# A change to a kernel

A Trainium2 kernel in Tile. Each change is traced through the code before it is run; then its result is given, and at the end why.

## The inputs

From the reference program:

~~~python
D_MODEL = 1024
BATCH = 1
SEQ = 256
DEPTH = 2
N_HEADS = 16
HEAD_DIM = D_MODEL // N_HEADS
N_MIXERS = 2
GRID_W = 64
NA_ROWS = 8
NA_COLS = 16
DIL_GROUPS = ((128, 1), (512, 4), (2048, 16))
N_GROUPS = len(DIL_GROUPS)
BAND_BLOCK = 128
D_FF = -(-8 * D_MODEL // (3 * 256)) * 256
RMS_EPS = 1e-6
NEG_INF = -1e30
N_A_LAYERS = (DEPTH + 1) // 2
N_B_LAYERS = DEPTH // 2
MEM_LEN = 256
EPS = 1e-6
N_NORMS = 8
D_FF_2 = 2816
RW_HEADS = 8
RW_HEAD_DIM = 64
RW_WIDTH = RW_HEADS * RW_HEAD_DIM
RW_DECAY_RANK = 64
RW_AAA_RANK = 64
RW_GATE_RANK = 128
RW_LN_EPS = 64e-5
RW_SIZES = (RW_WIDTH, RW_WIDTH, RW_WIDTH, RW_DECAY_RANK, RW_AAA_RANK, RW_GATE_RANK)
RW_IN = 3 * RW_WIDTH + RW_DECAY_RANK + RW_AAA_RANK + RW_GATE_RANK
RT_HEADS = 4
RT_KEY_DIM = 128
RT_VAL_DIM = 128
RT_WIDTH = RT_HEADS * RT_VAL_DIM
RT_CHUNK = 128
RT_ROPE_BASE = 10000.0
RT_SIZES = (RT_HEADS * RT_KEY_DIM, RT_HEADS * RT_KEY_DIM, RT_WIDTH, RT_WIDTH)
RT_IN = 2 * RT_HEADS * RT_KEY_DIM + 2 * RT_WIDTH
def setup_inputs(seed=0):
    out = dict(first_inputs(seed))
    for name, value in second_inputs(seed + 1).items():
        if name != "x":
            out[name + "_2"] = value
    return out
def setup_inputs(seed=0):
    import zlib
    import numpy as np
    out = dict(_drawn_inputs(seed))
    spreads = {}
    factors = {'mem_norm_g_2': 3.376,
     'rw_w2_2': 3.726,
     'rw_a0_2': 3.626,
     'rw_k_k_2': 2.827,
     'rw_ln_g_2': 6.831,
     'rw_ln_b_2': 6.542,
     'rt_gn_g_2': 6.495,
     'rt_gn_b_2': 6.355,
     'dsa_q_norm_g_2': 6.546,
     'dsa_kv_norm_g_2': 8.0,
     'sc_conv_b_2': 55.553}
    for name, (base, spread) in spreads.items():
        noise = np.random.default_rng([zlib.crc32(name.encode()), seed]).standard_normal(out[name].shape)
        drawn = base * np.exp(spread * noise) if base else spread * noise
        out[name] = __import__('jax').numpy.asarray(drawn.astype(out[name].dtype))
    for name, factor in factors.items():
        out[name] = (out[name] * factor).astype(out[name].dtype)
    return out
~~~

## The kernel

This version passes the check below. Parts that the changes do not touch are left out, as marked.

~~~python
from contextlib import ExitStack
import numpy as np
import concourse.bass as bass
import concourse.tile as tile
from concourse import mybir
from concourse.masks import make_identity
F32 = mybir.dt.float32
F32R = mybir.dt.float32r
BF16 = mybir.dt.bfloat16
AF = mybir.ActivationFunctionType
ALU = mybir.AluOpType
AX = mybir.AxisListType
PSUM = bass.MemoryType.PSUM
P = 128
D = 1024
S = 256
NT = S // P
KT = D // P
FF = 2816
WC = 1024
# ... lines 21 to 28 stand in the diff
def first(f):
    def g(self, *a, **k):
        with self.tc.high_priority():
            return f(self, *a, **k)
# ... lines 33 to 36 left out
class Net:
    def __init__(self, ctx, tc, inputs, arrays):
# ... lines 39 to 42 left out
        self.cst = ent(tc.tile_pool(name="cst", bufs=1))
        self.xp = ent(tc.tile_pool(name="xp", bufs=1))
        self.np_ = ent(tc.tile_pool(name="np", bufs=2))
        self.ap = ent(tc.tile_pool(name="sb", bufs=2))
        self.dr = ent(tc.tile_pool(name="dr", bufs=1, space=bass.MemoryType.DRAM))
        self.ps = ent(tc.tile_pool(name="ps", bufs=2, space=PSUM))
        nc = self.nc
        self.ident = self.cst.tile([P, P], F32, name="ident")
        make_identity(nc, self.ident)
# ... lines 52 to 59 left out
    def t(self, name, *dims, dt=F32):
        n = int(np.prod(dims))
        tag, size, bufs = next(z for z in SLOTS if n <= z[1])
        v = self.ap.tile([P, size], dt, tag=tag, name=name, bufs=bufs)[:, :n]
        if len(dims) == 1:
            return v
        ax = "abcd"[:len(dims)]
        return v.rearrange(f"p ({' '.join(ax)}) -> p {' '.join(ax)}", **dict(zip(ax, dims)))
    def pt(self, tag, name, *dims):
        return self.ps.tile([P, *dims], F32, tag=tag, name=name, bufs=4 if tag == "acc" else 2)
# ... lines 70 to 76 left out
    def blocks(self, name, ws):
        ch, n = [], []
        for w in ws:
            nk = max(i for i in (1, 2, 4, 8) if i * w.shape[1] <= WC)
            ch.append([pk(w, k, nk, slice(0, w.shape[1])) for k in range(0, KT, nk)])
            n.append((w.shape[1], nk))
        it = iter(self.stream(name, sum(ch, [])))
        return [[(next(it), cols, nk) for _ in c] for c, (cols, nk) in zip(ch, n)]
    def split(self, src, cols=D, kt=1):
        nc = self.nc
        n = kt * cols
        raw, h, l = (self.ap.tile([P, WC], dt, tag=t, name=t, bufs=WBUFS[t])[:, :n] for t, dt in (("wr", F32), ("wh", F32R), ("wl", F32R)))
        nc.sync.dma_start(raw, src)
        self.split_to(h, l, raw)
        return (h.rearrange("p (k c) -> p k c", k=kt), l.rearrange("p (k c) -> p k c", k=kt))
    def split_to(self, a, b, src):
        self.nc.scalar.activation(a, src, AF.Copy)
        self.nc.vector.tensor_sub(b, src, a.bitcast(F32))
    def mm3(self, ps, xh, xl, wh, wl, start, stop):
        t = self.nc.tensor
        t.matmul(ps, xh, wh, start=start, stop=False)
        t.matmul(ps, xh, wl, start=False, stop=False)
        t.matmul(ps, xl, wh, start=False, stop=stop)
# ... lines 100 to 112 left out
    def table(self, src, name, *dims):
        t = self.t(name, *dims)
        self.nc.sync.dma_start(t, src)
        return t
    def rstd(self, ss, n, eps, scale=1.0):
# ... lines 118 to 126 left out
    def squares(self, src):
        ss = self.np_.tile([P, 2], F32, tag="ss", name="ss", bufs=6)
# ... lines 129 to 133 left out
    def post_norm(self, tt, acc, gb, scale):
        nc = self.nc
        ss = self.squares(lambda n: acc[n])
        hg = []
        for n in range(2):
            t = self.np_.tile([P, 512], F32, tag="hg", name="hg", bufs=3)
            nc.vector.tensor_mul(t, acc[n], gb[:, n * 512:(n + 1) * 512])
            hg.append(t)
        r = self.rstd(ss, D, EPS, scale)
        for n in range(2):
            xs = self.x[tt][:, n * 512:(n + 1) * 512]
            nc.vector.scalar_tensor_tensor(xs, hg[n], r, xs, op0=ALU.mult, op1=ALU.add)
    def xhalf(self, tt, x=None):
        x = (x or self.x)[tt]
        return lambda n: x[:, n * 512:(n + 1) * 512]
    @first
    def pre_norm(self, tt, gcol, x=None):
        nc = self.nc
        for n in range(2):
            tp = self.pt("tr", "tp", 4, P)
# ... lines 154 to 161 left out
    def pre_norm_full(self, tt, gcol):
        nc = self.nc
        r = self.rstd(self.squares(self.xhalf(tt)), D, EPS)
        dg = self.np_.tile([P, P], F32, tag="dg", name="dg")
        nc.vector.tensor_scalar_mul(dg, self.ident, r)
        for n in range(2):
            tp = self.pt("tr", "tp", 4, P)
            for k in range(4):
                nc.tensor.matmul(tp[:, k, :], self.x[tt][:, (4 * n + k) * P:(4 * n + k + 1) * P], dg, start=True, stop=True)
            t = self.np_.tile([P, 4, P], F32, tag="xg", name="xg")
            nc.vector.tensor_mul(t, tp, gcol[:, 4 * n:4 * n + 4].unsqueeze(2).to_broadcast([P, 4, P]))
            k, c = slice(4 * n, 4 * n + 4), slice(tt * P, tt * P + P)
            self.split_to(self.xh[:, k, c], self.xl[:, k, c], t)
# ... lines 175 to 178 left out
    def rows(self, rs):
        nc = self.nc
        ps = self.pt("tr", "rbp", S)
        for tt in range(NT):
            dg = self.np_.tile([P, P], F32, tag="dg", name="dg")
            nc.vector.tensor_scalar_mul(dg, self.ident, rs[tt])
            nc.tensor.matmul(ps[:, tt * P:(tt + 1) * P], self.ones, dg, start=True, stop=True)
        t = self.t("rb", S)
        nc.scalar.copy(t, ps)
        return t
    def proj_tok(self, w, c0, cn, x=None, skew=False):
        xh, xl = x or (self.xh, self.xl)
        ps = [self.pt("mm", "pt", 512)[:, :cn] for tt in range(NT)]
        nk = w[0][0].shape[1]
        for tt, i in [(t, i) for t in range(NT) for i in range(len(w))] if skew else [(t, i) for i in range(len(w)) for t in range(NT)]:
# ... lines 194 to 199 left out
    def proj_feat(self, w, c0, cn=P, nkt=KT, x=None):
        ps = self.pt("mm", "pf", S)[:cn, :]
        xh, xl = x or (self.xh, self.xl)
        k = 0
        for wh, wl in w:
            for j in range(wh.shape[1]):
                self.mm3(ps, wh[:, j, c0:c0 + cn], wl[:, j, c0:c0 + cn], xh[:, k, :], xl[:, k, :],
                         k == 0, k == nkt - 1)
                k += 1
        return ps
    def tail(self, part, done, early=1, beside=iter(())):
        for tt, k in [(0, 0), (0, 1)] + [(1, k) for k in range(early)] + [(0, 2), (0, 3)]:
            for n in range(2):
                part(k, tt, n)
            next(beside, None)
        done(0)
        for n in range(2):
# ... lines 217 to 223 stand in the diff
        self.out_begun = True
        ws = {}
        def part(i, tt, n):
            t, c, k = slice(tt * P, tt * P + P), slice(n * 512, n * 512 + 512), order[i]
            self.mm3(acc[tt][n], oh[k // 4][:, k % 4, t], ol[k // 4][:, k % 4, t], ws[i][0][:, 0, c], ws[i][1][:, 0, c],
                     i == 0, i == nkt - 1)
        for i in range(nkt):
            ws[i] = self.split(wo[order[i]])
            if i < nkt - 4:
                for tt in range(NT):
                    for n in range(2):
                        part(i, tt, n)
                    next(beside, None)
# ... lines 237 to 243 stand in the diff
            oh = self.ap.tile([P, KT, S], F32R, tag="UV", name="oh", bufs=1)
            r = [[oh[:, 0:4], oh[:, 4:8]]] + r
        return r
    def softmax(self, s, sums):
        nc = self.nc
        rv = self.np_.tile([P, 1], F32, tag="rv", name="rv", bufs=4)
        nc.vector.reciprocal(rv, sums)
        nc.vector.tensor_scalar_mul(s, s, rv)
    def col(self, name):
        return self.np_.tile([P, 1], F32, tag=name, name=name, bufs=6)
    def ph_na(self):
# ... lines 255 to 258 left out
        wo = self.stream("na_o", [pk(inp["na_w_o"][0], i, 1, slice(0, D)) for i in range(8)])
# ... lines 260 to 265 left out
        bias = []
        for tt in range(NT):
            q, k = slice(tt * P, tt * P + P), slice(96 * tt, 96 * tt + 160)
            bias.append(full[:, r[None, k] - r[q, None] + 7, c[q, None], c[None, k]])
        bias = self.dram("na_bias", np.stack(bias, axis=2).reshape(8, 2, P, 320).transpose(0, 2, 1, 3))
        xn = self.dram("x_na", inp["x"][0][NA_ORDER])
        xn = [self.table(xn[tt * P:tt * P + P], "mx", D) for tt in range(NT)]
# ... lines 273 to 275 left out
        oh, ol = self.heads_out(True)
        v = [self.t("v", D) for tt in range(NT)]
        for g in range(2):
            ws = [self.split(*c) for c in wv[g]]
            for tt, ps in enumerate(self.proj_tok(ws, 0, 512, skew=g == 0)):
                nc.scalar.mul(v[tt][:, 512 * g:512 * g + 512], ps, rs[tt])
        self.load_x()
        gb = self.bcast_gain(self.dram("na_gpost", inp["norm_mix_post"][0]))
# ... lines 284 to 287 left out
        work = []
        for j in range(8):
            bt = self.table(bias[j], "bt", 2, 320)
            ws = [self.split(*c) for c in wqk[j]]
            q, k = self.t("q", S), self.t("k", S)
            for t, c, f in ((q, 0, rb8), (k, P, rb)):
                nc.vector.tensor_mul(t, self.proj_feat(ws, c), f)
                for z in work:
                    next(z, None)
            work = work[-1:] + [self.na_heads(j, v, q, k, bt, oh[j // 4][:, j % 4, :], ol[j // 4][:, j % 4, :])]
        for z in work:
            next(z, None)
        self.out_proj(wo, oh, ol, gb, 1.0, beside=work[1])
    def na_heads(self, j, v, q, k, bt, oh, ol):
        nc = self.nc
        ss, pts = {}, []
        for tt in range(NT):
            w = slice(96 * tt, 96 * tt + 160)
            for hh in range(2):
                r = slice(64 * hh, 64 * hh + 64)
                sp = self.pt("acc", "sp", 160)
# ... lines 309 to 311 left out
                sums, nmx = self.col("sums"), self.col("nmx")
# ... lines 313 to 316 left out
        for hh in range(2):
# ... lines 318 to 324 left out
        ot = self.pt("acc" if j < 7 else "mm", "ot", S)
        for kk in range(2):
# ... lines 327 to 332 left out
    def ph_dil(self):
# ... lines 334 to 337 left out
        wo = self.stream("dil_o", [pk(inp["dil_w_o"][0], i, 1, slice(0, D)) for i in range(8)])
# ... lines 339 to 342 left out
        neg = np.float32(-1e30)
        half = lambda g, b: slice(256 + 64 * ((g - 1) ^ b), 320 + 64 * ((g - 1) ^ b))
        for tt in range(NT):
# ... lines 346 to 355 left out
        bias = self.dram("dil_bias", tb)
# ... lines 357 to 362 left out
        for tt in range(NT):
            nc.sync.dma_start(self.x[tt], xd[tt * P:tt * P + P])
        oh, ol = self.heads_out(True)
        work = iter(())
        for j in range(8):
            if j % 2 == 0:
                v = [self.t("v", 3, 256) for tt in range(NT)]
                for i in range(2):
                    ws = [self.split(*c) for c in wv[j + i]]
# ... lines 372 to 384 left out
            for g in range(3):
                ws = [self.split(*c) for c in wqk[3 * j + g]]
# ... lines 387 to 391 left out
            work = self.dil_heads(j, v, q, k, bt, half, oh[j // 4][:, j % 4, :], ol[j // 4][:, j % 4, :])
        next(work)
        gb = self.bcast_gain(self.dram("dil_gpost", inp["norm_mix_post"][1]))
        self.out_proj(wo, oh, ol, gb, 1.0, beside=work)
    def dil_heads(self, j, v, q, k, bt, half, oh, ol):
        nc = self.nc
        ss, pts = {}, {}
        for tt in range(NT):
            tr = slice(tt * P, tt * P + P)
            sp = [self.pt("acc", "sp", 384) for hh in range(2)]
# ... lines 402 to 410 left out
            for hh in range(2):
                s = ss[hh, tt] = self.t("s", 384)
                sums, nmx = self.col("sums"), self.col("nmx")
# ... lines 414 to 418 left out
        for tt in range(NT):
# ... lines 420 to 426 left out
        ot = self.pt("acc" if j < 7 else "mm", "ot", S)
        for tt in range(NT):
# ... lines 429 to 438 left out
    def ffn(self, name, wg, wu, wd, gpre, gpost, scale):
# ... lines 440 to 446 left out
        acc = [[self.pt("acc", "acc", 512) for n in range(2)] for tt in range(NT)]
        hT, ws = {}, {}
# ... lines 449 to 457 left out
        def turn(i, hs):
            hh, hl = hT[i] = [self.t(n, 2, S, dt=F32R) for n in ("hh", "hl")]
            for tt in range(NT):
                t = slice(tt * P, tt * P + P)
                tp = self.pt("tr", "tp", 2, P)
                for k in range(2):
                    nc.tensor.transpose(tp[:, k, :], hs[tt][:, k * P:(k + 1) * P], self.ident)
                self.split_to(hh[:, :, t], hl[:, :, t], tp)
                yield
# ... lines 467 to 481 left out
        gb = self.bcast_gain(self.dram(name + "_gpost", gpost))
# ... lines 483 to 485 left out
    def mem_norm(self):
# ... lines 487 to 490 left out
        for tt in range(NT):
            m = self.table(mem[tt * P:(tt + 1) * P, :], "mx", D)
            ss = self.squares(lambda n: m[:, 512 * n:512 * n + 512])
            nc.vector.tensor_scalar_mul(m, m, self.rstd(ss, D, EPS))
            for n in range(2):
                tp = self.pt("tr", "tp", 4, P)
# ... lines 497 to 508 left out
            kv = self.ap.tile([P, 2, D], F32, tag="UV", name="kv", bufs=1)
# ... lines 510 to 528 left out
        for _ in range(steps):
            next(self.mem[l], None)
    def xattn(self, l):
# ... lines 532 to 534 left out
        wo = self.stream(f"xo{l}", [pk(inp["xa_wo_2"][l], c, 1, slice(0, D)) for c in range(4)])
# ... lines 536 to 540 left out
        gb = self.bcast_gain(self.dram(f"x{l}_gpost", ng[5]))
        oh, ol = ([self.t(n, 4, S, dt=F32R)] for n in ("oh", "ol"))
        rb = self.rows(rs)
        nc.vector.tensor_scalar_mul(rb, rb, 128.0 ** -0.5)
        work = []
        for h in range(4):
            if h % 2 == 0:
                ws = [self.split(*c) for c in wq[h // 2]]
# ... lines 549 to 552 left out
            work = work[-2:] + [self.xa_head(h, q, k, v, oh[0], ol[0])]
        for z in work:
            next(z, None)
        last = (next(z, None) for z in (work[1], work[2], work[2]))
        self.out_proj(wo, oh, ol, gb, 1.0, beside=last, early=1)
    def xa_head(self, h, q, k, v, oh, ol):
        nc = self.nc
        ss = []
        for tt in range(NT):
            sp = self.pt("acc", "sp", S)
            nc.tensor.matmul(sp, q[:, tt * P:(tt + 1) * P], k[:, h, :], start=True, stop=True)
            sums, nmx = self.col("sums"), self.col("nmx")
# ... lines 565 to 570 left out
        pt = self.pt("tr", "ptp", 2, S)
        for tt in range(NT):
            for kk in range(2):
                nc.tensor.transpose(pt[:, kk, tt * P:(tt + 1) * P], ss[tt][:, kk * P:(kk + 1) * P], self.ident)
        pts = self.t("pts", 2, S)
        nc.scalar.copy(pts, pt)
        yield
        ot = self.pt("acc" if h < 2 else "mm", "ot", S)
        for kk in range(2):
            nc.tensor.matmul(ot, v[:, kk, P * h:P * h + P], pts[:, kk, :], start=kk == 0, stop=kk == 1)
        self.split_to(oh[:, h, :], ol[:, h, :], ot)
# ... lines 582 to 585 left out
    def ph_ev(self):
# ... lines 587 to 594 left out
        wb = self.blocks("ev_in", [np.concatenate([w[:, a:a + n] for a, n in c], axis=1) for c in cols])
        wo = self.stream("ev_o", [pk(inp["ev_w_out_2"][0], i, 1, slice(0, D)) for i in range(8)])
        col = lambda a: a.reshape(-1, P).T
        pf = self.dram("ev_pf", np.concatenate([col(inp[n][0]) for n in (
# ... lines 599 to 613 left out
        acc = lambda name, *dims: self.pt("acc", name, *dims)
        pft = self.small(pf, "pft", 50)
        self.new_xT()
        for tt in range(NT):
# ... lines 618 to 620 left out
        w2t = self.table(w2a, "w2t", 512)
        mskt = self.table(msk, "mskt", P)
        rstt = self.table(rst, "rstt", S)
        neg = self.np_.tile([P, 22], F32, name="neg", bufs=1)
        nc.vector.tensor_scalar(neg[:, 0:14], mu, -1.0, 1.0, ALU.mult, ALU.add)
        nc.vector.tensor_scalar_mul(neg[:, 14:18], k_k, -1.0)
        nc.vector.tensor_scalar(neg[:, 18:22], k_a, -1.0, 1.0, ALU.mult, ALU.add)
        def mix(ps, i, out):
# ... lines 629 to 635 stand in the diff
        mix(self.proj_feat(ws, 0), 12, wa)
        mix(self.proj_feat(ws, P), 13, sgx)
        nc.scalar.activation(sgx, sgx, AF.Sigmoid)
        nc.scalar.activation(wa[0:64, :], wa[0:64, :], AF.Tanh)
        cs, av = self.t("cs", 4, S), self.t("av", 4, S)
        for j in range(4):
            f = slice(P * j, P * j + P)
            ps = acc("zps", S)
            nc.tensor.matmul(ps, w2t[0:64, f], wa[0:64, :], start=True, stop=True)
            sg = self.t("sg", S)
            nc.scalar.activation(sg, ps, AF.Sigmoid, bias=w0[:, j:j + 1])
            nc.vector.tensor_tensor_scan(cs[:, j, :], rstt, sg, 0.0, op0=ALU.mult, op1=ALU.add)
            ps = acc("aps", S)
            nc.tensor.matmul(ps, w2t[64:128, f], wa[64:128, :], start=True, stop=True)
            nc.scalar.activation(av[:, j, :], ps, AF.Sigmoid, bias=a0[:, j:j + 1])
        ar, bkT = [], []
        UV = self.ap.tile([P, 4, 512], F32, tag="UV", name="UV", bufs=1)
        A = self.ap.tile([P, 4, 8, P], F32, tag="A", name="A", bufs=1)
# ... lines 654 to 667 stand in the diff
            nc.scalar.activation(Pi, cs[:, j, :], AF.Exp, scale=C)
# ... lines 669 to 674 stand in the diff
            nc.vector.tensor_scalar_max(ssm, ss, 1e-24)
            nc.vector.reciprocal(ssm, ssm)
            nk = self.t("nk", S)
            nc.scalar.mul(nk, k, neg[:, 14 + j:15 + j])
            ar.append(self.t("ar", 4, 2, 64))
            nc.vector.tensor_mul(ar[j][:, :, 0, :], c4(nk), Pp[:, :, 0:64])
            nc.vector.tensor_mul(ar[j][:, :, 1, :], c4(r), Pp[:, :, 1:65])
# ... lines 682 to 685 left out
            nc.vector.tensor_mul(bk[:, :, 0, :], c4(nk), c4(ssm))
            ka = self.t("ka", S)
            nc.scalar.activation(ka, av[:, j, :], AF.Identity, scale=one(k_a), bias=neg[:, 18 + j:19 + j])
# ... lines 689 to 694 stand in the diff
            nc.scalar.activation(bv[:, j, :], bv[:, j, :], AF.Identity, bias=one(ln_b))
            for hh in range(2):
                ps = acc("Aps", 4, P)
                q = slice(64 * hh, 64 * hh + 64)
                for c in range(4):
                    nc.tensor.matmul(ps[:, c, :], bk[q, c].rearrange("p a b -> p (a b)"),
                                     ar[j][q, c].rearrange("p a b -> p (a b)"), start=True, stop=True)
                nc.vector.tensor_mul(A[:, :, 2 * j + hh, :], ps, mskt[:, None, :].to_broadcast([P, 4, P]))
            tp = self.pt("tr", "bktp", 4, P)
            for c in range(4):
                nc.tensor.transpose(tp[:, c, :], bk[:, c].rearrange("p a b -> p (a b)"), self.ident)
            bkT.append(self.t("bkT", 4, P))
            nc.scalar.copy(bkT[j], tp)
            tp = self.pt("tr", "vtp", NT, P)
            for tt in range(NT):
# ... lines 710 to 726 stand in the diff
            b = slice(32 * q, 32 * q + 32)
            nc.gpsimd.memset(Th[64 * q:64 * q + 64].rearrange("p i j -> p (i j)")[:, 16 * q::33], 1.0)
            nc.vector.transpose(Aw[b], Av[b, :, b].rearrange("p h t -> p t h"))
            nc.scalar.copy(Aw[64 + 32 * q:96 + 32 * q], Aw[b])
        for u in range(31):
# ... lines 732 to 742 stand in the diff
        for q in range(2):
            b = slice(32 * q, 32 * q + 32)
# ... lines 745 to 751 stand in the diff
            ps = self.pt("acc", "G1ps", 16, 32)
            for hc in range(16):
                nc.tensor.matmul(ps[32:64, hc, :], Av[0:32, 16 * hf + hc, 32:64], T1[:, :, 16 * hf + hc], start=True, stop=True)
            nc.scalar.copy(G1[32:64, 16 * hf:16 * hf + 16, :], ps[32:64])
        yield
        for hf in range(2):
            ps = self.pt("acc", "T21ps", 16, 32)
            for hc in range(16):
                n = 16 * hf + hc
                nc.tensor.matmul(ps[0:32, hc, :], G1[32:64, n, :], Av[32:64, n, 32:64], start=True, stop=True)
            nc.scalar.copy(Av[0:32, 16 * hf:16 * hf + 16, 32:64], ps[0:32])
# ... lines 763 to 790 stand in the diff
                for h, j, q, f in hs:
                    nc.tensor.matmul(sp[q, j, :], bkT[j][:, c, q], UV[:, c, f], start=True, stop=True)
                Sn = self.t("St", 4, 64)
                pc = PC[:, :, c:c + 1].to_broadcast([P, 4, 64])
                if c:
                    nc.vector.tensor_add(Sn, sp, St)
# ... lines 797 to 802 stand in the diff
            for h, j, q, f in hs:
                even = c and h % 2 == 0
                nc.tensor.matmul(Y[:, h, :], A[:, c, h, 64:128], UV[:, c, f], start=True, stop=not even)
                if c:
                    nc.tensor.matmul(Y[:, h, :] if even else Y2[:, j, :], ar[j][q, c, 1, :], St[q, j, :], start=not even, stop=True)
            if c % 2 == 0:
                ys = self.t("ys", 8, 64)
                t = slice(tt * P, tt * P + P)
                gt = self.pt(bank(0), "gt", 4, P)
                for j in range(4):
                    nc.tensor.matmul(gt[:, j, :], g2t[:, P * j:P * j + P], sgx[:, t], start=True, stop=True)
                gl, gbv = self.t("gl", 4, P), self.t("gbv", 4, P)
                nc.vector.tensor_mul(gl, gt, ln_g.unsqueeze(2).to_broadcast([P, 4, P]))
                nc.vector.tensor_mul(gbv, gt, bv[:, :, t])
            nc.scalar.copy(ys[o], Y)
            if c:
                ye = ys[o].rearrange("p (j a) d -> p j a d", a=2)[:, :, 1, :]
# ... lines 820 to 834 stand in the diff
        mn, vr = st[:, 0:nh, 0], st[:, 0:nh, 1]
        bc = lambda z: z.unsqueeze(2).to_broadcast([P, nh, n])
        nc.vector.reduce_sum(mn, y, axis=AX.X)
        nc.vector.tensor_scalar_mul(mn, mn, 1.0 / n)
        yc, sq = self.t("yc", nh, n), self.t("ysq", nh, n)
        nc.vector.tensor_sub(yc, y, bc(mn))
        nc.scalar.activation(sq, yc, AF.Square)
        nc.vector.reduce_sum(vr, sq, axis=AX.X)
        nc.vector.tensor_scalar(vr, vr, 1.0 / n, eps, ALU.mult, ALU.add)
        nc.gpsimd.tensor_tensor(vr, vr, self.mhalf[:, 0:1].to_broadcast([P, nh]), op=ALU.pow)
        nc.vector.tensor_mul(yc, yc, bc(vr))
        return yc.rearrange("p h d -> p (h d)")
    def turn(self, y):
        tp = self.pt("tr", "gtp", 4, P)
        for k in range(4):
            self.nc.tensor.transpose(tp[:, k, :], y[:, k * P:(k + 1) * P], self.ident)
        return tp
    def ret(self, wb, trig, dec, gn_g, gn_b):
        nc = self.nc
        trigt = self.table(trig.rearrange("p (a s) -> p a s", a=2), "trigt", 2, S)
        dt = self.table(dec.rearrange("h p s -> p h s"), "dec", 4, S)
        vr = self.t("vr", NT, 512)
        ps = [self.pt("mm", "pt", 512) for tt in range(NT)]
        for i, c in enumerate(wb[0]):
            wh, wl = self.split(*c)
# ... lines 860 to 864 left out
            yield False
        for tt in range(NT):
            nc.scalar.copy(vr[:, tt, :], ps[tt])
        ro = self.t("ro", NT, 512)
        def scores(h, q, k):
            sc = []
            for jt in range(NT):
                n = S - P * jt
                ps = self.pt("acc", "rs", S)[:, :n]
                nc.tensor.matmul(ps, k[:, jt * P:(jt + 1) * P], q[:, jt * P:], start=True, stop=True)
                st = self.t("rst", S)
                nc.vector.tensor_mul(st[:, :n], ps, dt[:, h, :n])
                sc.append(st)
            yield
            f = slice(P * h, P * h + P)
            o = self.pt("acc", "ro", NT, P)
            nc.tensor.matmul(o[:, 0, :], sc[0][:, 0:P], vr[:, 0, f], start=True, stop=True)
# ... lines 882 to 888 stand in the diff
            for i in range(2):
                a, b = self.t("ra", S), self.t("rb", S)
                ps = self.proj_feat(ws, P * i)
                with self.tc.high_priority():
                    nc.scalar.copy(a, ps)
                    nc.scalar.copy(b[0:64, :], a[64:128, :])
                    nc.scalar.copy(b[64:128, :], a[0:64, :])
                    nc.vector.tensor_mul(a, a, trigt[:, 0, :])
                    nc.gpsimd.tensor_mul(b, b, trigt[:, 1, :])
# ... lines 898 to 912 stand in the diff
        for tt in range(NT):
            t = slice(tt * P, tt * P + P)
            tp = self.turn(yc[tt])
            yf = self.t("ryf", 4, P)
            for k in range(4):
                nc.scalar.activation(yf[:, k, :], tp[:, k, :], AF.Identity, scale=gn_g[:, k:k + 1], bias=gn_b[:, k:k + 1])
            nc.vector.tensor_mul(yf, yf, sg[:, :, t])
            self.split_to(oh[:, :, t], ol[:, :, t], yf)
            yield True
    def ph_od(self):
# ... lines 923 to 928 left out
        wo = self.stream("od_o", [pk(inp["od_w_out_2"][0], i, 1, slice(0, D)) for i in range(8)])
        wuq = self.dram("od_uq", pk(inp["dsa_w_uq_2"][0].reshape(256, 512), 0, 2, slice(0, 512)))
        wqi = self.dram("od_qi", pk(inp["dsa_w_qi_2"][0].reshape(256, 512), 0, 2, slice(0, 512)))
        wuk = self.dram("od_uk", inp["dsa_w_uk_2"][0].reshape(4, P, P).transpose(1, 0, 2))
        wuv = self.dram("od_uv", inp["dsa_w_uv_2"][0].transpose(1, 0, 2))
# ... lines 934 to 940 left out
        wds = [self.split(*c) for c in wd]
# ... lines 942 to 945 left out
        qi = self.table(wqi.rearrange("p (k c) -> p k c", k=2), "qi", 2, 512)
        uq = self.table(wuq.rearrange("p (k c) -> p k c", k=2), "uq", 2, 512)
        cqT, kT, ck = self.t("cqT", 2, S), self.t("kT", 2, S), self.t("ck", NT, P)
        wi = self.np_.tile([P, NT, 8], F32, name="wi", bufs=1)
        for tt, ps in enumerate(self.proj_tok(wds, 0, 456, skew=True)):
            t = slice(tt * P, tt * P + P)
            pd = self.t("pd", 512)
            nc.scalar.mul(pd[:, :456], ps, rs[tt])
            nc.vector.tensor_scalar_mul(wi[:, tt, :], pd[:, 448:456], 512.0 ** -0.5)
            nc.scalar.copy(pd[:, 448:512], pd[:, 384:448])
            for a, n, dst in ((0, 256, pd[:, 0:256]), (256, 128, ck[:, tt, :])):
                ss = self.col("sums")
                junk = self.np_.tile([P, 512], BF16, tag="junk", name="junk", bufs=1)
                nc.scalar.activation(junk[:, :n], pd[:, a:a + n], AF.Square, accum_out=ss)
                nc.vector.scalar_tensor_tensor(dst, pd[:, a:a + n], self.rstd(ss, n, EPS), gqk[:, a:a + n], op0=ALU.mult, op1=ALU.mult)
            tp = self.pt("tr", "tp", 4, P)
            for i, src in enumerate((pd[:, 0:128], pd[:, 128:256], ck[:, tt, :], pd[:, 384:512])):
                nc.tensor.transpose(tp[:, i, :], src, self.ident)
            nc.vector.tensor_copy(cqT[:, :, t], tp[:, 0:2, :])
            nc.vector.tensor_copy(kT[:, :, t], tp[:, 2:4, :])
# ... lines 966 to 980 stand in the diff
            t = slice(tt * P, tt * P + P)
            cz.append(self.t("cz", S)[:, :n])
            nc.gpsimd.memset(cz[tt], 0.0)
            nc.gpsimd.affine_select(out=cz[tt], in_=cz[tt], compare_op=ALU.is_ge, fill=-1e30, base=tt * P,
                                    pattern=[[-1, n]], channel_multiplier=1)
            sc.append(self.t("sc", S)[:, :n])
            for h in range(8):
                r = slice(64 * (h % 2), 64 * (h % 2) + 64)
                ps = self.pt("acc", "ips", S)[:, :n]
                nc.tensor.matmul(ps, qiT[r, h // 2, t], kiT[r, :n], start=True, stop=True)
# ... lines 991 to 1047 stand in the diff
            ws = [self.split(*c) for c in wc[2 * f]]
# ... lines 1049 to 1054 stand in the diff
            nc.vector.scalar_tensor_tensor(y, u[:, 1:S + 1], cwt[:, f, 1:2], y, op0=ALU.mult, op1=ALU.add)
            nc.vector.scalar_tensor_tensor(y, u[:, 0:S], cwt[:, f, 0:1], y, op0=ALU.mult, op1=ALU.add)
            nc.vector.tensor_mul(y, y, rb)
            yield
            ws = [self.split(*c) for c in wc[2 * f + 1]]
            nc.vector.tensor_mul(y, self.proj_feat(ws, 0), y)
            self.split_to(oh[:, f, :], ol[:, f, :], y)
            yield
    def load_x(self, order=DIL_ORDER):
        xin = self.dram("x", self.inp["x"][0] if order is None else self.inp["x"][0][order])
        for tt in range(NT):
            self.nc.sync.dma_start(self.x[tt], xin[tt * P:tt * P + P])
    def run(self, out, phases):
        nc = self.nc
        yout = out.rearrange("(t p) d -> t p d", p=P)
        self.x = [self.xp.tile([P, D], F32, tag=f"x{tt}", name="x") for tt in range(NT)]
        if phases[0] != "na":
            self.load_x(None if "dil" not in phases else DIL_ORDER)
        for ph in phases:
            getattr(self, "ph_" + ph)()
# ... lines 1075 to 1081 stand in the diff
                 i["norm_ffn_pre"][0], i["norm_ffn_post"][0], 1.0)
    def ph_f1(self):
        i = self.inp
        self.ffn("f1", i["ffn_w_gate"][1], i["ffn_w_up"][1], i["ffn_w_down"][1],
# ... lines 1086 to 1099 left out
def kernel(**inputs):
    import concourse.bacc as _bacc
    from concourse.bass_utils import run_bass_kernel_spmd as _run
# ... lines 1103 to 1111 left out
~~~

## The check

Each version is built for the chip and then run in the instruction-level simulator with its race detector on. The run must end, and the outputs must be finite and agree with the reference within bounds. A version can fail by a data race, a semaphore race, a deadlock, NaN or inf, wrong values, a read of memory that it has not written, or a refusal by the build. The simulator fills memory that was never written with NaN and refuses most reads of bytes that still belong to an earlier tile. Tile gives a tile its slot at its first write; tiles of one tag take their slots in the order in which the code first writes them, while other ready work may be reordered; a deadlock over slots is found when the kernel is built. The race detector takes semaphore waits and drains, with what follows from them, as order. Queue order serves between TensorE's matmuls and transposes, except in the row-tile case below; on another engine it does not order a compute instruction's write after an earlier compute instruction's read, whatever the distance. It also counts as data races, when nothing orders them, two engines on one PSUM bank and 32-partition quadrant, reads included; two matmuls from different row tiles of one tiling mode into one bank and quadrant; and two Pool instructions in which different Q7 cores both read or both write the same 16 partitions, the cores being counted from each operand's start partition. A wait on an engine's compute instruction covers its earlier compute instructions. Most reads of SBUF or PSUM bytes last written under another tensor's name are refused, padding included.

## Change 1, to the kernel above

~~~diff
--- before.py
+++ after.py
@@ -21,8 +21,6 @@
 EPS = 1e-6
 SLOTS = (("t1", 260, 15), ("t2", 512, 14), ("t4", 1024, 8))
 FILL = {"na": "0", "f0": "0", "dil": "0", "f1": "0", "g00": "0", "ev": "011", "xa0": "1", "g01": "1", "g10": "1", "od": "1"}
-TS = 7
-TW = 3
 WBUFS = {"wr": 3, "wh": 5, "wl": 5}
 TOK = np.arange(S).reshape(4, 4, 4, 4)
 NA_ORDER, DIL_ORDER = TOK.transpose(1, 2, 0, 3).reshape(S), TOK.transpose(3, 2, 0, 1).reshape(S)
@@ -217,7 +215,7 @@
             for k in range(early, 4):
                 part(k, 1, n)
         done(1)
-    def out_proj(self, wo, oh, ol, gb, scale, order=None, beside=iter(()), early=1):
+    def out_proj(self, wo, oh, ol, gb, scale, order=None, beside=iter(()), early=1, late=None):
         nkt = 4 * len(oh)
         acc = [[self.pt("acc", "oacc", 512) for n in range(2)] for tt in range(NT)]
         order = order or list(range(nkt))
@@ -237,7 +235,7 @@
             if i == nkt - 5:
                 for _ in beside:
                     pass
-        self.tail(lambda k, tt, n: part(nkt - 4 + k, tt, n), lambda tt: self.post_norm(tt, acc[tt], gb, scale), early, beside)
+        self.tail(lambda k, tt, n: part(nkt - 4 + k, tt, n), lambda tt: self.post_norm(tt, acc[tt], gb, scale), early, late or beside)
     def heads_out(self, own=False):
         r = [[self.t(n, 4, S, dt=F32R) for _ in range(2)] for n in ("oh", "ol")[own:]]
         if own:
@@ -629,7 +627,7 @@
             p, q = self.t("pp", S + 1), self.t("mixq", S)
             nc.gpsimd.memset(p[:, 0:1], 0.0)
             nc.scalar.copy(p[:, 1:], ps)
-            nc.scalar.mul(q, ps, neg[:, i:i + 1])
+            nc.vector.tensor_scalar_mul(q, p[:, 1:], neg[:, i:i + 1])
             nc.vector.scalar_tensor_tensor(out, p[:, 0:S], mu[:, i:i + 1], q, op0=ALU.mult, op1=ALU.add)
         ws = [self.split(*c) for c in wb[0]]
         wa, sgx = self.t("wa", S), self.t("sgx", S)
@@ -654,14 +652,8 @@
         PC = self.np_.tile([P, 4, 4], F32, name="PC", bufs=1)
         bv = self.t("bv", 4, S)
         c4 = lambda t: t.rearrange("p (c t) -> p c t", c=4)
-        for j in range(4):
+        def factors(j, r, k, v):
             one = lambda a: a[:, j:j + 1]
-            ws = [self.split(*c) for c in wb[1 + 2 * j]]
-            r, k, v = self.t("r", S), self.t("k", S), self.t("v", S)
-            mix(self.proj_feat(ws, P), 4 + j, k)
-            mix(self.proj_feat(ws, 0), j, r)
-            ws = [self.split(*c) for c in wb[2 + 2 * j]]
-            mix(self.proj_feat(ws, 0), 8 + j, v)
             Pp, Pi = self.t("Pp", 4, 65), self.t("Pi", S)
             nc.gpsimd.memset(Pp[:, :, 0:1], 1.0)
             nc.scalar.activation(Pp[:, :, 1:65], c4(cs[:, j, :]), AF.Exp, scale=-C)
@@ -669,6 +661,7 @@
             nc.gpsimd.tensor_copy(PC[:, j, :], Pp[:, :, 64])
             sq = self.t("sq", S)
             nc.scalar.activation(sq, k, AF.Square, scale=one(k_k))
+            yield
             ss = acc("ss", S)
             nc.tensor.matmul(ss, self.blk, sq, start=True, stop=True)
             ssm = self.t("ssm", S)
@@ -689,6 +682,8 @@
             nc.vector.tensor_mul(k, k, ka)
             nc.gpsimd.tensor_mul(bk[:, :, 1, :], c4(k), c4(Pi))
             nc.vector.scalar_tensor_tensor(k, r, one(r_k), k, op0=ALU.mult, op1=ALU.mult)
+            yield
+            yield
             bs = acc("bs", S)
             nc.tensor.matmul(bs, self.blk, k, start=True, stop=True)
             nc.vector.tensor_mul(bv[:, j, :], bs, v)
@@ -710,17 +705,48 @@
                 nc.tensor.transpose(tp[:, tt, :], v[:, tt * P:(tt + 1) * P], self.ident)
             for half in range(2):
                 nc.scalar.copy(UV[64:128, :, P * j:P * j + P].rearrange("p (a b) f -> p a b f", a=2)[:, :, half, :], tp[64 * half:64 * half + 64])
+        work = iter(())
+        for j in range(4):
+            r, k, v = self.t("r", S), self.t("k", S), self.t("v", S)
+            for i, (t, c, m) in enumerate(((k, P, 4), (r, 0, 0), (v, 0, 8))):
+                if i != 1:
+                    ws = [self.split(*c_) for c_ in wb[1 + 2 * j + i // 2]]
+                mix(self.proj_feat(ws, c), m + j, t)
+                next(work, None)
+            for _ in work:
+                pass
+            work = factors(j, r, k, v)
         self.out_begun = False
         main = self.rwkv(A, UV, ar, bkT, PC, bv, sgx, g2, ln_g, ln_b)
         for lead in self.ret(wb[9:], trig, dec, gn_g, gn_b):
-            if lead:
-                next(main, None)
+            next(main if lead else work, None)
         gb = self.bcast_gain(self.dram("ev_gpost", ng[3]))
         (oh, ol), (rh, rl) = self.rw_o, self.ret_o
-        self.out_proj(wo, (oh, rh), (ol, rl), gb, 1.0, order=[4, 5, 6, 7, 0, 1, 2, 3], beside=main, early=0)
+        def late():
+            for _ in range(4):
+                yield
+            yield from self.rw_last
+        self.out_proj(wo, (oh, rh), (ol, rl), gb, 1.0, order=[4, 5, 6, 7, 0, 1, 2, 3], beside=main, early=0, late=late())
     def rwkv(self, A, UV, ar, bkT, PC, bv, sgx, g2, ln_g, ln_b):
         nc = self.nc
         Av = A.rearrange("p c h t -> p (c h) t")
+        hs = [(h, h // 2, slice(64 * (h % 2), 64 * (h % 2) + 64), slice(64 * h, 64 * h + 64)) for h in range(8)]
+        aT = []
+        def early():
+            for c in range(4):
+                X = self.pt("acc", "X", 512)[0:64]
+                for h, j, q, f in hs:
+                    nc.tensor.matmul(X[:, f], A[64:128, c, h, 0:64], UV[64:128, c, f], start=True, stop=True)
+                nc.scalar.copy(UV[0:64, c, :], X)
+                yield
+            for j in range(4):
+                tp = self.pt("tr", "atp", 3, P)[0:64]
+                for c in range(3):
+                    nc.tensor.transpose(tp[:, c, :], ar[j][:, c + 1, 0, :], self.ident)
+                aT.append(self.t("aT", 3, P))
+                nc.scalar.copy(aT[j][0:64], tp)
+                yield
+        pre = early()
         Aw, Th, Tw = self.t("Aw", 32, 32), self.t("Th", 32, 16), self.t("Tw", 32, 32)
         nc.gpsimd.memset(Th, 0.0)
         for q in range(2):
@@ -732,11 +758,14 @@
             m, n = 31 - u, u // 2 + 1
             pr = self.t("pr", m, n)
             i = nc.vector.tensor_mul(pr, Aw[:, u + 1:, u:u + 1].to_broadcast([P, m, n]), Th[:, u:u + 1, 0:n].to_broadcast([P, m, n]))
-            if u % TS == 0 and u:
+            if u % 4 == 0 and u:
                 self.tc.keep_in_program_order(i)
             nc.vector.tensor_add(Th[:, u + 1:, 0:n], Th[:, u + 1:, 0:n], pr)
-            if u % TS == TS - 1:
+            if u % 4 == 3:
+                next(pre, None)
                 yield
+        for _ in pre:
+            pass
         w3 = Tw[0:64]
         for q in range(2):
             nc.scalar.copy(w3.rearrange("p i (j z) -> p i j z", z=2)[:, :, :, q], Th[64 * q:64 * q + 64])
@@ -745,7 +774,7 @@
             nc.vector.transpose(Av[b, :, b].rearrange("p h t -> p t h"), w3[b])
         T1 = self.t("T1", D)[0:32, :].rearrange("p (j h) -> p j h", j=32)
         nc.vector.transpose(T1, w3[0:32].rearrange("p i j -> p j i"))
-        for _ in range(TW):
+        for _ in range(3):
             yield
         G1 = self.t("G1", 32, 32)
         for hf in range(2):
@@ -763,28 +792,39 @@
         g2t = self.table(g2, "g2t", 512)
         oh, ol = self.rw_o = [self.t(n, 4, S, dt=F32R) for n in ("oh", "ol")]
         yield
-        St = None
         bank = lambda i: ("mm", "tr")[i] if self.out_begun else "acc"
-        hs = [(h, h // 2, slice(64 * (h % 2), 64 * (h % 2) + 64), slice(64 * h, 64 * h + 64)) for h in range(8)]
-        for c in range(4):
-            X = self.pt(bank(0), "X", 512)[0:64]
-            X2 = self.pt(bank(1), "X2", 4, 64)[0:64] if c else None
-            for h, j, q, f in hs:
-                odd = c and h % 2
-                nc.tensor.matmul(X[:, f], A[64:128, c, h, 0:64], UV[64:128, c, f], start=True, stop=not odd)
-                if c:
-                    nc.tensor.matmul(X[:, f] if odd else X2[:, j, :], ar[j][q, c, 0, :], St[q, j, :], start=not odd, stop=True)
-            Xs = self.t("Xs", 512)
-            nc.scalar.copy(Xs[0:64, :], X)
-            if c:
-                xe = Xs[0:64, :].rearrange("p (j a f) -> p j a f", j=4, a=2)[:, :, 0, :]
-                nc.vector.tensor_add(xe, X2, xe)
-            yield
+        def by_T(c):
             U = self.pt(bank(0), "U", 512)[0:64]
             for h, j, q, f in hs:
-                nc.tensor.matmul(U[:, f], A[0:64, c, h, 0:64], Xs[0:64, f], start=True, stop=True)
+                nc.tensor.matmul(U[:, f], A[0:64, c, h, 0:64], UV[0:64, c, f], start=True, stop=True)
             nc.scalar.copy(UV[0:64, c, :], U)
+        by_T(0)
+        for j in range(4):
+            ps = self.pt(bank(1), "Ta", 3, 64)
+            for c in range(3):
+                for hh in range(2):
+                    q = slice(64 * hh, 64 * hh + 64)
+                    nc.tensor.matmul(ps[q, c, :], aT[j][0:64, c, q], A[0:64, c + 1, 2 * j + hh, 0:64], start=True, stop=True)
+            nc.vector.tensor_copy(ar[j][:, 1:4, 0, :], ps)
+        yield
+        def close(yc, gl, gbv, t):
+            tp = self.turn(yc)
+            nc.vector.tensor_mul(gl, gl, tp)
+            nc.vector.tensor_add(gl, gl, gbv)
+            self.split_to(oh[:, :, t], ol[:, :, t], gl)
             yield
+        St, done = None, iter(())
+        for c in range(4):
+            if c == 3:
+                next(done)
+            if c:
+                U = [self.pt(bank(i), "U", 4, 64)[0:64] for i in range(2)]
+                for h, j, q, f in hs:
+                    nc.tensor.matmul(U[h % 2][:, j, :], ar[j][q, c, 0, :], St[q, j, :], start=True, stop=True)
+                for i in range(2):
+                    u = UV[0:64, c, :].rearrange("p (j a f) -> p j a f", j=4, a=2)[:, :, i, :]
+                    nc.vector.tensor_add(u, u, U[i])
+                yield
             Sn = None
             if c < 3:
                 sp = self.pt(bank(0), "Sp", 4, 64)
@@ -797,6 +837,7 @@
                     nc.vector.tensor_mul(Sn, Sn, pc)
                 else:
                     nc.vector.tensor_mul(Sn, sp, pc)
+                by_T(c + 1)
             tt, o = c // 2, slice(64 * (c % 2), 64 * (c % 2) + 64)
             Y = self.pt(bank(0), "Y", 8, 64)[o]
             Y2 = self.pt(bank(1), "Y2", 4, 64)[o] if c else None
@@ -820,15 +861,9 @@
                 nc.vector.tensor_add(ye, Y2, ye)
             St = Sn
             if c % 2:
-                yc = self.group_norm(ys, 8, 64, 64e-5)
+                done = close(self.group_norm(ys, 8, 64, 64e-5), gl, gbv, t)
             yield
-            if c % 2:
-                if c == 3:
-                    yield
-                tp = self.turn(yc)
-                nc.vector.tensor_mul(gl, gl, tp)
-                nc.vector.tensor_add(gl, gl, gbv)
-                self.split_to(oh[:, :, t], ol[:, :, t], gl)
+        self.rw_last = done
     def group_norm(self, y, nh, n, eps):
         nc = self.nc
         st = self.np_.tile([P, 8, 2], F32, tag="gs", name="gs", bufs=2)
@@ -882,7 +917,7 @@
             nc.tensor.matmul(o[:, 1, :], sc[0][:, P:], vr[:, 0, f], start=True, stop=False)
             nc.tensor.matmul(o[:, 1, :], sc[1][:, 0:P], vr[:, 1, f], start=False, stop=True)
             nc.scalar.copy(ro[:, :, f], o)
-        last = iter(())
+        last = []
         for h in range(4):
             ws = [self.split(*c) for c in wb[1 + h]]
             qk = []
@@ -898,15 +933,17 @@
                     nc.gpsimd.tensor_add(a, a, b)
                 qk.append(a)
                 yield True
-                next(last, None)
-            last = scores(h, *qk)
+                for z in last:
+                    next(z, None)
+            last = last[-1:] + [scores(h, *qk)]
         sg = self.t("sgT", 4, S)
         for i in range(2):
             ws = [self.split(*c) for c in wb[5 + i]]
             for k in range(2):
                 nc.scalar.activation(sg[:, 2 * i + k, :], self.proj_feat(ws, P * k), AF.Silu)
                 yield True
-                next(last, None)
+                for z in last:
+                    next(z, None)
                 if 2 * i + k == 1:
                     yc = [self.group_norm(ro[:, tt, :].rearrange("p (h d) -> p h d", h=4), 4, P, EPS) for tt in range(NT)]
         oh, ol = self.ret_o = [self.t(n, 4, S, dt=F32R) for n in ("roh", "rol")]
@@ -966,15 +1003,17 @@
         ckT, kiT = kT[:, 0, :], kT[:, 1, :]
         oh, ol = self.heads_out()
         conv = self.conv(wc, cwt, self.rows(rs), oh[1], ol[1])
-        qT, qiT = self.t("qT", 4, S), self.t("qiT", 4, S)
-        for wt, dst in ((qi, qiT), (uq, qT)):
+        for _ in range(4):
+            next(conv)
+        def queries(wt, name):
+            dst = self.t(name, 4, S)
             for f in range(4):
                 ps = self.pt("acc", "qps", S)
                 for k in range(2):
                     nc.tensor.matmul(ps, wt[:, k, f * P:f * P + P], cqT[:, k, :], start=k == 0, stop=k == 1)
                 nc.scalar.copy(dst[:, f, :], ps)
-        uk = self.table(wuk, "uk", 4, P)
-        uv = self.table(wuv, "uv", 8, 64)
+            return dst
+        qiT = queries(qi, "qiT")
         cz, sc, add = [], [], []
         for tt in range(NT):
             n = (tt + 1) * P
@@ -991,57 +1030,74 @@
                 rl = self.t("rl", S)[:, :n]
                 nc.scalar.activation(rl, ps, AF.Relu)
                 nc.vector.scalar_tensor_tensor(sc[tt], rl, wi[:, tt, h:h + 1], cz[tt] if h == 0 else sc[tt], op0=ALU.mult, op1=ALU.add)
-            next(conv)
+            if tt == 0:
+                qT = queries(uq, "qT")
+            else:
+                next(conv)
+        uk = self.table(wuk, "uk", 4, P)
+        uv = self.table(wuv, "uv", 8, 64)
         for i in range(8):
             for tt in range(NT):
                 m8 = self.np_.tile([P, 8], F32, tag="m8", name="m8", bufs=4)
                 nc.vector.max(m8, sc[tt])
                 nc.vector.match_replace(sc[tt], m8, sc[tt], -3e38)
-            if i % 4 == 3:
-                next(conv)
         for tt in range(NT):
             add.append(self.t("am", S)[:, :sc[tt].shape[1]])
             nc.vector.tensor_scalar(add[tt], sc[tt], -2e38, -1e30, ALU.is_gt, ALU.mult)
             nc.vector.tensor_tensor(add[tt], add[tt], cz[tt], op=ALU.min)
+        ql = []
         for j in range(4):
-            ql, pts = [], []
+            ql.append(self.t("ql", 2, S))
             for hh in range(2):
                 r = slice(64 * hh, 64 * hh + 64)
                 ps = self.pt("acc", "lps", S)
                 nc.tensor.matmul(ps, uk[r, j, :], qT[r, j, :], start=True, stop=True)
-                ql.append(self.t("ql", S))
-                nc.scalar.mul(ql[hh], ps, 0.125)
-            for hh in range(2):
-                pt = self.pt("tr", "ptp", 2, S)
-                for tt in range(NT):
-                    n = (tt + 1) * P
-                    t = slice(tt * P, tt * P + P)
-                    sp = self.pt("acc", "sp", S)[:, :n]
-                    nc.tensor.matmul(sp, ql[hh][:, t], ckT[:, :n], start=True, stop=True)
-                    s = self.t("s", S)[:, :n]
-                    sums, nmx = self.col("sums"), self.col("nmx")
-                    nc.vector.tensor_tensor_reduce(s, sp, add[tt], -1.0, 3e38, ALU.add, ALU.min, nmx)
-                    nc.scalar.activation(s, s, AF.Exp, bias=nmx, scale=-1.0, accum_out=sums)
-                    self.softmax(s, sums)
-                    for kk in range(tt + 1):
-                        nc.tensor.transpose(pt[:, kk, t], s[:, kk * P:(kk + 1) * P], self.ident)
-                pts.append(self.t("pts", 2, S))
-                nc.scalar.copy(pts[hh][:, 0, :], pt[:, 0, :])
-                nc.scalar.copy(pts[hh][:, 1, P:], pt[:, 1, P:])
-            ols = []
-            for hh in range(2):
-                ps = self.pt("acc", "olp", S)
-                nc.tensor.matmul(ps, ck[:, 0, :], pts[hh][:, 0, :], start=True, stop=False)
-                nc.tensor.matmul(ps[:, P:], ck[:, 1, :], pts[hh][:, 1, P:], start=False, stop=True)
-                ols.append(self.t("ols", S))
-                nc.scalar.copy(ols[hh], ps)
-            ot = self.pt("acc", "ot", S)
-            for hh in range(2):
-                nc.tensor.matmul(ot[64 * hh:64 * hh + 64, :], uv[:, 2 * j + hh, :], ols[hh], start=True, stop=True)
-            self.split_to(oh[0][:, j, :], ol[0][:, j, :], ot)
+                nc.scalar.mul(ql[j][:, hh, :], ps, 0.125)
+        for _ in range(3):
+            next(conv)
+        work = []
+        for j in range(4):
+            work.append(self.od_heads(j, ql[j], ckT, ck, add, uv, oh[0][:, j, :], ol[0][:, j, :]))
+            for z in work:
+                next(z, None)
             next(conv)
         gb = self.bcast_gain(self.dram("od_gpost", ng[3]))
-        self.out_proj(wo, oh, ol, gb, 1.0, order=[4, 5, 6, 7, 0, 1, 2, 3])
+        last = (next(work[i], None) for i in (1, 2, 3, 2, 3, 3))
+        self.out_proj(wo, oh, ol, gb, 1.0, order=[4, 5, 6, 7, 0, 1, 2, 3], beside=last)
+    def od_heads(self, j, ql, ckT, ck, add, uv, oh, ol):
+        nc = self.nc
+        ss, pts, ols = {}, [], []
+        for hh in range(2):
+            for tt in range(NT):
+                n = (tt + 1) * P
+                sp = self.pt("acc", "sp", S)[:, :n]
+                nc.tensor.matmul(sp, ql[:, hh, tt * P:tt * P + P], ckT[:, :n], start=True, stop=True)
+                s = ss[hh, tt] = self.t("s", S)[:, :n]
+                sums, nmx = self.col("sums"), self.col("nmx")
+                nc.vector.tensor_tensor_reduce(s, sp, add[tt], -1.0, 3e38, ALU.add, ALU.min, nmx)
+                nc.scalar.activation(s, s, AF.Exp, bias=nmx, scale=-1.0, accum_out=sums)
+                self.softmax(s, sums)
+        yield
+        for hh in range(2):
+            pt = self.pt("tr", "ptp", 2, S)
+            for tt in range(NT):
+                for kk in range(tt + 1):
+                    nc.tensor.transpose(pt[:, kk, tt * P:(tt + 1) * P], ss[hh, tt][:, kk * P:(kk + 1) * P], self.ident)
+            pts.append(self.t("pts", 2, S))
+            nc.scalar.copy(pts[hh][:, 0, :], pt[:, 0, :])
+            nc.scalar.copy(pts[hh][:, 1, P:], pt[:, 1, P:])
+        yield
+        for hh in range(2):
+            ps = self.pt("acc" if j < 2 else "mm", "olp", S)
+            nc.tensor.matmul(ps, ck[:, 0, :], pts[hh][:, 0, :], start=True, stop=False)
+            nc.tensor.matmul(ps[:, P:], ck[:, 1, :], pts[hh][:, 1, P:], start=False, stop=True)
+            ols.append(self.t("ols", S))
+            nc.scalar.copy(ols[hh], ps)
+        yield
+        ot = self.pt("acc" if j < 1 else "mm", "ot", S)
+        for hh in range(2):
+            nc.tensor.matmul(ot[64 * hh:64 * hh + 64, :], uv[:, 2 * j + hh, :], ols[hh], start=True, stop=True)
+        self.split_to(oh, ol, ot)
     def conv(self, wc, cwt, rb, oh, ol):
         nc = self.nc
         for f in range(4):
@@ -1049,6 +1105,7 @@
             u, hs, gc, y = self.t("u", S + 2), self.t("hs", S), self.t("gcv", S), self.t("y", S)
             nc.gpsimd.memset(u[:, 0:2], 0.0)
             nc.vector.tensor_mul(hs, self.proj_feat(ws, 0), rb)
+            yield
             nc.vector.tensor_mul(gc, self.proj_feat(ws, P), rb)
             nc.vector.tensor_mul(u[:, 2:], hs, gc)
             nc.scalar.activation(y, u[:, 2:], AF.Identity, bias=cwt[:, f, 3:4], scale=cwt[:, f, 2:3])
@@ -1075,7 +1132,8 @@
             for l in FILL.get(ph, ""):
                 self.fill(int(l))
         for tt in range(NT):
-            nc.sync.dma_start(yout[tt], self.x[tt])
+            for n in range(2):
+                nc.sync.dma_start(yout[tt][:, n * 512:n * 512 + 512], self.xhalf(tt)(n))
     def ph_f0(self):
         i = self.inp
         self.ffn("f0", i["ffn_w_gate"][0], i["ffn_w_up"][0], i["ffn_w_down"][0],
~~~

### Trace

1. Hunks in order.
 - `TS`, `TW` removed; their uses become 4 and 3.
 - `out_proj` gains `late`; `tail` receives `late or beside`.
 - `mix`: `q` is now made by VectorE from `p` (tag t1) instead of by ScalarE from PSUM.
 - The `j` body becomes generator `factors` (three yields), run beside the next `mix` calls; its last instance runs on `ret`'s False yields.
 - `late()` in `ph_ev` carries `self.rw_last` into the tail.
 - `rwkv`: `early()` writes X into `UV[0:64]` and transposes `ar` into four `aT` tiles (3·128 = 384, tag t2); `by_T`, the `Ta` products, a rewritten `c` loop, and `close` as a generator.
 - `ret`: `last` becomes a list.
 - `ph_od`: `queries`, `od_heads`, and conv steps moved; `conv` gains a yield.
 - `run`: the output is stored in two halves per token tile.

2. `mix`. `nc.scalar.copy(p[:, 1:], ps)` writes 256 columns, and `tensor_scalar_mul(q, p[:, 1:], neg[:, i:i + 1])` reads exactly those. All operands are SBUF, with a [P,1] scalar. Column 0 has its memset and is read only by the last line. This closes.

3. `factors`. The loop gives k (weights `wb[1+2j]`, column P, index 4+j), r (same weights, column 0, index j) and v (`wb[2+2j]`, index 8+j): the old pairing. One instance needs four `next` calls: three yields and the end. For j < 3 the loop makes three, and `for _ in work` finishes the previous one. For j = 3, `ret` yields False once per chunk of `wb[0]`. Its PSUM tiles are 512 wide, so nk = 2 and there are four chunks; four calls finish it. `main` first runs on a True yield, so `ar`, `bkT` and `UV` are complete by then.

4. `early()` has eight yields. u = 3, 7, ..., 27 give seven steps, and `for _ in pre` runs the rest. `aT[j][0:64]` is written, and `Ta` reads `aT[j][0:64, c, q]`: the same half. `by_T(c)` reads `UV[0:64, c]`, which `early` filled, then overwrites it.
 In `Ta`, both `hh` contract over partitions 0-63, so they share row tiles and differ only by output quadrants. In the c loop, even and odd heads contract over rows 0-63 and 64-127, but go to `U[0]` and `U[1]`, which are separate PSUM tiles. No row-tile conflict stands here.

5. Do the t2 slots (14) run into a cycle? After `Th` ends: `ar` 4, `bkT` 4, `aT` 4 = 12. `ret` then runs two `group_norm` calls: yc0 and ysq0 make 14; ysq0 frees; yc1 makes 14; ysq1 must wait. Among what can free a slot is `aT`, whose last reads are the `Ta` matmuls, later in the code. Between the two, the path to `Ta` is G1, T21 and `by_T(0)`, which use t4 tiles and "acc" banks (`out_begun` is False), with no later t2 tile. That work is independent of ysq1 and may be reordered past it, so the wait is not circular on the printed lines.
 At c = 2: `ar` and `bkT` 8, the held yc, gl, gbv 3, then the new gl, gbv, ys 3 after g2t's last read = 14. It fits. No cycle is found.

6. How far does `main` get during `ret`? True yields: 4·2 for heads, 4 for `sg`, 2 for the last loop = 14. Yields of `main`: 7 in the u loop, 3, one after G1, one after `g2t`, one after `Ta`, then c = 0. Thus 14 steps end at c = 0's yield. The rest goes to `out_proj` as `beside`: nkt = 8, eight steps over i = 0..3, and at `i == nkt - 5`, i = 3, it is drained. So `main` is finished before `tail`, and `self.rw_last = done` is set.

7. Who writes the second token half of `rw_o`? `close` is the only writer of `oh[:, :, t]`, `ol[:, :, t]`. The instance made at c = 1 (t = 0:128) is advanced by `if c == 3: next(done)`. The instance made at c = 3 (t = 128:256) is only stored in `rw_last`. A generator does nothing until it is advanced, so its body runs only if `late()` reaches `yield from self.rw_last`.

8. Count the advances of `late`. `tail` is printed whole. With `early=0` its list is `[(0, 0), (0, 1)] + [] + [(0, 2), (0, 3)]`, four entries, each ending in `next(beside, None)`: four advances. `late()` begins `for _ in range(4): yield`.
 - Advance 1 stops at the first yield.
 - Advance 2 stops at the second.
 - Advance 3 stops at the third.
 - Advance 4 stops at the fourth.
 Entering `yield from self.rw_last` needs a fifth.

9. Is there a fifth advance anywhere? After the list come `done(0)`, then `for n in range(2)` with `for k in range(early, 4): part(k, 1, n)`, then `done(1)`. No `next` stands there. The drain in `out_proj` acts on `beside`, which is `main`, and not on `late`. Nothing else names `late` or `rw_last`. The line numbers 210-219 are contiguous, so no left-out line sits in `tail`. The fifth advance does not exist.

10. What reads the missing half? `part(k, 1, n)` in `tail` calls index nkt-4+k = 4..7. With `order=[4, 5, 6, 7, 0, 1, 2, 3]` that is `order[i]` = 0..3, so `oh[0]` and `ol[0]`, which are the `rw_o` tiles, at `[:, k, 128:256]`. All sixteen parts of tt = 1 in the tail read them as matmul operands: four k, two n, both the high and low halves. These tiles are tag t4, given a slot by the first `close` write of columns 0:128. Columns 128:256 of each of the four blocks were never written under this name. They are either NaN fill or bytes of an earlier t4 tile, most likely the latter, since t4 slots are reused throughout; the simulator refuses such a read. The c = 1 half is sound: it is written at the start of c = 3, before the tail.

11. Remaining places. `ret`: `scores` has two steps, and each head gives two advances, so the second list entry is already exhausted and harmless. `od`: conv now has 3·4 = 12 yields, and the calls are 4 + 1 + 3 + 4 = 12, so the last `split_to` is reached. Heads: work[0] gets 4 steps, work[1] 3, work[2] 2, work[3] 1; `(1, 2, 3, 2, 3, 3)` supplies exactly the rest, drained at i = 3. `queries(uq)` runs before `ql`. The output halves cover columns 0:512 and 512:1024.

12. Weighing. The slot pressure in step 5 is a wait that independent work relieves. The missing `close` is certain on every schedule: the program never contains those writes, while the tail's matmuls read the columns. The forecast is a refused read of `rw_o` tokens 128-255 in the `ev` output projection, ahead of any comparison of values.

Verdict before the run: it reads memory that it has not written, or goes out of bounds (chance of passing: 3 in 100).

### Result

The version read memory that it had not written, or went out of bounds.

~~~text
RuntimeError: Attempt to read data for sbuf tensor oh_11454 (id: 2057) accessed memory that's potentially conflicting with
  - vr_10557 (line 61, 
~~~

## Trying a fix

Steps 7 to 10 found it. `oh_11454` is likely the `oh` of `rw_o`; its unwritten half holds bytes of `vr_10557`. Line 61, where the message is cut, belongs to `vr_10557`. The last `close` must run on `tail`'s fourth advance, hence three idle yields.

~~~diff
--- before.py
+++ after.py
@@ -724,5 +724,5 @@
         (oh, ol), (rh, rl) = self.rw_o, self.ret_o
         def late():
-            for _ in range(4):
+            for _ in range(3):
                 yield
             yield from self.rw_last
~~~

Advances one to three stop at the idle yields; the fourth, after `part(3, 0, n)`, runs all of `close` up to its only yield. Both `split_to` writes then precede every tt = 1 part in the tail. New are four transposes into a "tr" tile and the reads of the held `yc`, `gl` and `gbv`; they add no t2 tile. A second fault in later phases, hidden so far, is the main risk, and a modest one. Chance of passing: 84 in 100.

The patched version passed the check.

The run confirms that advancing the last `close` before the tt = 1 parts removes the refused read, and that nothing behind it fails this check; the patched version was not run on a chip. The patch cures the fault and keeps the whole change, giving up one idle step of `late`. The count still holds only for `early=0`: with `early=1`, `part(0, 1, n)` would read those columns before `close` wrote them.

## Why change 1 failed

The deciding rule, no read of bytes that still belong to an earlier tile, comes from the check and the message. Before the change, the c = 3 `split_to` stood in `rwkv` itself, and the drain of `beside` at `i == nkt - 5` ran it before `tail`. A chip would be harmed too: by the code, the projection would multiply stale values for half of the tokens (not run).

The trace in hindsight. The forecast before the first run was right, by the right cause. Steps 8 and 9 decided it.

Step 10 is false in "All sixteen parts of tt = 1": four k times two n gives eight `part` calls, hence 24 matmuls, 16 reading `oh` and 8 reading `ol`. Step 11 is false in "the second list entry is already exhausted": `last[-1:] + [scores(h, *qk)]` puts the exhausted one first.

The result settles step 10's doubt between NaN fill and an earlier t4 tile in favour of the earlier tile. The patched version keeps the t2 slot pattern of step 5, so no deadlock was there. Step 5's reordering argument rested on the check's statement that other ready work may be reordered, and its slot count on the printed lines alone.

To carry over. When writes are moved into a generator that another loop advances, count the `next` calls that loop makes against the yields standing before the last write, and check that the write comes before its first reader.
